# A change to a kernel

A Trainium2 kernel in raw Bass. Each change is traced through the code before it is run; then its result is given, and at the end why.

## The inputs

From the reference program:

~~~python
D_MODEL = 1024
BATCH = 1
SEQ = 256
DEPTH = 2
HEAD_DIM = 64
S5_WIDTH = D_MODEL // 4
S5_GROUP = 16
S5_GROUPS = S5_WIDTH // S5_GROUP
S5_STATE = 64
MOBA_WIDTH = 3 * D_MODEL // 8
MOBA_HEADS = MOBA_WIDTH // HEAD_DIM
GDN_WIDTH = 3 * D_MODEL // 8
GDN_HEADS = GDN_WIDTH // HEAD_DIM
MIX_WIDTH = S5_WIDTH + MOBA_WIDTH + GDN_WIDTH
IN_SIZES = (S5_WIDTH, MOBA_WIDTH, MOBA_WIDTH, MOBA_WIDTH,
            GDN_WIDTH, GDN_WIDTH, GDN_WIDTH, GDN_WIDTH, GDN_HEADS, GDN_HEADS)
IN_COLS = sum(IN_SIZES)
MOBA_BLOCK = 256
MOBA_TOPK = 3
MOBA_QBLOCK = 32
GDN_CHUNK = 64
CONV_WIDTH = 4
D_FF = 7 * D_MODEL // 2
N_EXPERTS = 8
TOP_K = 2
N_DENSE = (DEPTH + 1) // 2
N_MOE = DEPTH // 2
DEEPNORM_ALPHA = (2 * DEPTH) ** 0.25
DEEPNORM_BETA = (8 * DEPTH) ** -0.25
LN_EPS = 1e-5
RMS_EPS = 1e-6
kernel_name = "hymba_s5_moba_gdn_deepnorm_moe"
F32 = jnp.float32
~~~

The reference program's inputs, by name, type and shape:

~~~text
x: float32 [1, 256, 1024]
w_in: float32 [2, 1024, 2956]
w_out: float32 [2, 1024, 1024]
s5_lam_re: float32 [2, 16, 64]
s5_lam_im: float32 [2, 16, 64]
s5_log_dt: float32 [2, 16]
s5_b_re: float32 [2, 16, 64, 16]
s5_b_im: float32 [2, 16, 64, 16]
s5_c_re: float32 [2, 16, 16, 64]
s5_c_im: float32 [2, 16, 16, 64]
s5_d: float32 [2, 16, 16]
s5_glu_w: float32 [2, 256, 256]
s5_glu_b: float32 [2, 256]
gdn_conv_w: float32 [2, 4, 1152]
gdn_a_log: float32 [2, 6]
gdn_dt_bias: float32 [2, 6]
gdn_norm_w: float32 [2, 64]
ln1_g: float32 [2, 1024]
ln1_b: float32 [2, 1024]
ln2_g: float32 [2, 1024]
ln2_b: float32 [2, 1024]
ffn_w_gate: float32 [1, 1024, 3584]
ffn_w_up: float32 [1, 1024, 3584]
ffn_w_down: float32 [1, 3584, 1024]
moe_router: float32 [1, 1024, 8]
moe_w_gate: float32 [1, 8, 1024, 3584]
moe_w_up: float32 [1, 8, 1024, 3584]
moe_w_down: float32 [1, 8, 3584, 1024]
~~~

## The kernel

This version passes the check below. Parts that the changes do not touch are left out, as marked.

~~~python
from contextlib import ExitStack
import numpy as np
import concourse.bass as bass
from concourse import mybir
ALU = mybir.AluOpType
ACT = mybir.ActivationFunctionType
F32 = mybir.dt.float32
F32R = mybir.dt.float32r
I32 = mybir.dt.int32
U32 = mybir.dt.uint32
AX_X = mybir.AxisListType.X
P = 128
D = 1024
T = 256
L = 2
NB = T // P
KT = D // P
S5W, MBW, GDW = 256, 384, 384
HD = 64
NH = 6
CH = 64
NC = T // CH
ST = 8
FF = 3584
FC = FF // 512
NE = 8
ROWS = 17 * P
FILLS = 2 * 17 - 1
ALPHA = float((2 * L) ** 0.25)
SCALE = HD ** -0.5
NEG = -1.0e30
C_U, C_Q, C_K, C_V = 0, 256, 640, 1024
C_G, C_Z = 1408, 2560
IN_COLS = 2956
ZAB = IN_COLS - C_Z
WIN = [(0, 512), (512, 512), (1024, 384), (1408, 512), (1920, 512), (2432, 524)]
SLOT = KT * 524
SLOTS = 4
PIECE = 2048
RAWS, PARTS = 7, 3
TOKENS_AT = 16
SEQ = [(w, 0, p) for w in "GU" for p in range(2)]
# ... lines 43 to 45 left out
AT = {key: r for r, key in enumerate(SEQ)}
NP = len(SEQ)
OPENING = SEQ[0:4]
ROUND = SEQ[4:NP - 2] + [(w, FC, p) for w in "GU" for p in range(2)] + SEQ[NP - 2:]
LAST = SEQ[4:]
# ... lines 51 to 54 left out
CO = {n: 128 * i for i, n in enumerate(_names)} | {n: 128 * len(_names) + 64 * i for i, n in enumerate(_halves)}
C_REV = 128 * len(_names) + 64 * len(_halves)
C_EPS6, C_EPS5, C_HPI, C_ONE = C_REV + 8, C_REV + 9, C_REV + 10, C_REV + 11
CW = C_REV + 12
# ... lines 59 to 63 left out
    def put(name, v):
        n = CH if name in _halves else P
        c[:, CO[name]:CO[name] + n] = v
# ... lines 67 to 87 left out
PO, PW = {}, 0
# ... lines 89 to 92 left out
A_XT, A_SLOTS = 0, KT * T
A_ZS = A_SLOTS + SLOTS * SLOT
A_ZF = A_ZS + 12544
A_PHASE = A_ZF + 9248
ARENA = A_PHASE + 2 * ST * T
A_RAW = A_SLOTS
A_XS = A_RAW + RAWS * PIECE
A_HI = A_XS + 2 * D * NB
A_LO = A_HI + PARTS * PIECE
A_HT = A_LO + PARTS * PIECE
A_SG = A_HT + 4096
A_H = A_SG + 1024
A_PK = A_H + 1024
assert A_PK + 1024 <= A_PHASE
O_BP, O_CP, O_M, O_S = 0, 2304, 4352, 8448
O_PT = 4352
O_LA, O_U = 0, 1536
O_DT, O_T, O_A, O_MM = 0, 768, 1536, 2304
O_SQ, O_RN = 512, 2816
assert O_MM + 2 * 768 <= 2 * ST * T
O_Y, O_SIG = 11264, 12032
O_QKV, O_Z = 0, 2304
O_UT, O_QKM, O_MV, O_CIN, O_GW = 3072, 3584, 5120, 5888, 8736
O_KV, O_KG, O_KD, O_UP, O_WT, O_VP, O_O, O_ST = 3072, 4608, 5376, 6144, 6912, 7680, 8448, 3072
def build(nc, x_in, w_in, w_out, consts, params, s5_b, glu_w, ln, wg, wu, wd, mg, mu, md, zeros, xg_rows, y_rows, out):
    ctx = ExitStack()
    with ctx:
        def sb(name, cols, dt=F32):
            return ctx.enter_context(nc.sbuf_tensor(name, [P, cols], dt))
        sems = {}
        def sem(name):
            sems[name] = ctx.enter_context(nc.semaphore(name))
            return sems[name]
        arena = sb("arena", ARENA)
        arena_at = nc.sbuf_base - 4 * ARENA
        def parts(name, at, cols):
            return nc.alloc_sbuf_tensor_at(name, [P, cols], F32R, offset=arena_at + 4 * at)
# ... lines 130 to 141 left out
        ps = ctx.enter_context(nc.psum_tensor("ps", [P, 8, 512], F32))
        def C(name, rows=slice(0, P)):
            return cst[rows, CO[name]:CO[name] + (CH if name in _halves else P)]
        ident = C("ident")
        def slot(s):
            return arena[:, A_SLOTS + s * SLOT:A_SLOTS + (s + 1) * SLOT]
        def zs(o, n):
            return arena[:, A_ZS + o:A_ZS + o + n]
        def zf(o, n):
            return arena[:, A_ZF + o:A_ZF + o + n]
# ... lines 152 to 170 left out
        def by_pair(t, o):
            return t[:, o:o + 12 * CH].rearrange("p (i c) -> p i c", i=12)
        def kk_col(i):
            return P * (i % 4 if i < 6 else i % 2 if i < 8 else i - 8)
        def chunk_rows(c):
            return slice(CH * c, CH * (c + 1))
        OWN_BANK, CROSS_BANK = (3, 6, 1), (2, 5, 0)
        def crossed(i):
            return i % 4 < 2
        def turned_rows(i, c):
            return chunk_rows(1 - c if crossed(i) else c)
        def both_banks(g):
            own, cross = OWN_BANK[g], CROSS_BANK[g]
            return ps[:, cross:own + 1:own - cross, 0:128].rearrange("p k (i c) -> p k i c", i=2)
        def by_two(t):
            return t.rearrange("p (k i) c -> p k i c", i=2)
        U = by_pair(arena, A_ZS + O_U)
        dt_, Tm, A = by_pair(phase, O_DT), by_pair(phase, O_T), by_pair(phase, O_A)
        M = [by_pair(phase, O_MM), by_pair(phase, O_MM + 12 * CH)]
        tg = A
        LA = zs(O_LA, 24 * CH).rearrange("p (i w c) -> p i w c", i=12, w=2)
        kv = zf(O_KV, 1536).rearrange("p (w b n) -> p w b n", w=2, b=2)
        kg = zf(O_KG, 768).rearrange("p (b n) -> p b n", b=2)
        kd = zf(O_KD, 768).rearrange("p (b n) -> p b n", b=2)
        up = zf(O_UP, 768).rearrange("p (b n) -> p b n", b=2)
        wT = zf(O_WT, 768).rearrange("p (j t) -> p j t", j=3)
        w_by_chunk = zf(O_WT, 768).rearrange("p (g c s) -> p c g s", g=6, c=2)
        vp = zf(O_VP, 768).rearrange("p (b n) -> p b n", b=2)
        o = zf(O_O, 768).rearrange("p (b n) -> p b n", b=2)
        S = zf(O_ST, 384).rearrange("p (j e) -> p j e", j=3)
        osq = up
        raw = [arena[:, A_RAW + PIECE * i:A_RAW + PIECE * (i + 1)] for i in range(RAWS)]
        hi = [parts(f"hi{i}", A_HI + PIECE * i, PIECE) for i in range(PARTS)]
        lo = [parts(f"lo{i}", A_LO + PIECE * i, PIECE) for i in range(PARTS)]
        xs = [parts(f"xs{i}", A_XS + NB * D * i, NB * D) for i in range(2)]
        xs_x = [t[:, :].rearrange("p (k t) -> p k t", k=KT) for t in xs]
        hT_d = [[parts(f"hTd{i}{q}", A_HT + 2048 * i + 1024 * q, 1024) for q in range(2)] for i in range(2)]
        hT_e = [[parts(f"hTe{i}{q}", (A_HT, A_HT + 1024, A_PK)[i] + 512 * q, 512) for q in range(2)] for i in range(3)]
        ye = arena[:, A_HT + 2048:A_HT + 2048 + D]
        xg_in = arena[:, A_HT + 3072:A_HT + 3072 + D]
        pick = score_rows[:, 2 * D:2 * D + T].rearrange("p (b s) -> p b s", b=2)
        y_in, y_in2 = (arena[:, a:a + 4 * D].rearrange("p (b k d) -> p b k d", b=2, k=2) for a in (A_XS, A_RAW))
        last_y = [parts(f"last_y{q}", a, D) for q, a in enumerate((A_HT + 1024, A_H))]
        pickT = parts("pickT", A_SG + 512, T)
        xg = [parts(f"xg{q}", A_XT + D * q, D) for q in range(2)]
        sg = arena[:, A_SG:A_SG + 1024]
        hh = arena[:, A_H:A_H + 1024]
        def sm(a, n):
            return small[:, a:a + n]
        ab = sm(0, 24).rearrange("p (b c) -> p b c", b=2)
        xx, l1, beta, g_i, gsum = sm(24, 12), sm(36, 12), sm(48, 12), sm(60, 12), sm(72, 48)
        eg, ekl, eS, rsum, rinv = sm(120, 12), sm(132, 12), sm(144, 24), sm(180, 12), sm(192, 12)
        nmax, ss = sm(204, 12), sm(216, 12)
        stats, mvar, rstd = sm(228, 12), sm(240, 2), sm(242, 1)
        nA = sm(244, 12)
        row_sum, neg_mean = rt[:, 140:141], rt[:, 141:142]
        std = sb("std", 4)
        gbh = sb("gbh", 4)
        def by_bh(t):
            return t.rearrange("p (r j b) -> p b j r", r=2, j=3)
        slot_loaded = [sem(f"slot_loaded_{s}") for s in range(SLOTS)]
        raw_loaded = [sem(f"raw_loaded_{s}") for s in range(RAWS)]
        hi_ready, lo_ready, piece_used = sem("hi_ready"), sem("lo_ready"), sem("piece_used")
        wo_used = sem("wo_used")
        x_loaded = [sem(f"x_loaded_{b}") for b in range(NB)]
        half_loaded = sem("half_loaded")
        cst_loaded, par_loaded, b_loaded, glu_loaded, ln_loaded = (
            sem(n) for n in ("cst_loaded", "par_loaded", "b_loaded", "glu_loaded", "ln_loaded"))
        ident_loaded, tail_loaded = sem("ident_loaded"), sem("tail_loaded")
        x_ready, xt_psum, xt_act, xt_dve = (sem(n) for n in ("x_ready", "xt_psum", "xt_act", "xt_dve"))
        proj_psum, proj_evac = sem("proj_psum"), sem("proj_evac")
        s5_step, s5_reduced, s5_sines = sem("s5_step"), sem("s5_reduced"), sem("s5_sines")
        phase_ready, c_ready = sem("phase_ready"), sem("c_ready")
        s5_params = sem("s5_params")
        bu_psum, bu_used, states_ready = sem("bu_psum"), sem("bu_used"), sem("states_ready")
        y_psum, y_sum, y_gelu, glu_psum, glu_sig = (sem(n) for n in ("y_psum", "y_sum", "y_gelu", "glu_psum",
                                                                      "glu_sig"))
        glu_bias = sem("glu_bias")
        sc_psum, sc_evac, sc_max, sc_exp, sc_norm = (sem(n) for n in ("sc_psum", "sc_evac", "sc_max", "sc_exp",
                                                                       "sc_norm"))
        pt_psum, pt_evac, pv_psum, pv_evac = (sem(n) for n in ("pt_psum", "pt_evac", "pv_psum", "pv_evac"))
        conv_done, silu_done, sq_done = sem("conv_done"), sem("silu_done"), sem("sq_done")
        nrm_psum, nrm_ln, nrm_ready, qk_ready = (sem(n) for n in ("nrm_psum", "nrm_ln", "nrm_ready", "qk_ready"))
        conv_v = sem("conv_v")
        m0_ready = sem("m0_ready")
        gate_in, gate_ln, beta_exp, g_ready, tg_ready = (sem(n) for n in ("gate_in", "gate_ln", "beta_exp",
                                                                            "g_ready", "tg_ready"))
        nA_exp = sem("nA_exp")
        gs_psum, gs_evac, gs_dve, gs_exp = (sem(n) for n in ("gs_psum", "gs_evac", "gs_dve", "gs_exp"))
        gb_psum, dt_exp = sem("gb_psum"), sem("dt_exp")
        kv_psum, kv_evac = sem("kv_psum"), sem("kv_evac")
        kk_psum, la_ready, m_ready = sem("kk_psum"), sem("la_ready"), sem("m_ready")
        u_ready, t_psum, t_ready = sem("u_ready"), sem("t_psum"), sem("t_ready")
        a_psum, a_evac, xy_psum, xy_used = (sem(n) for n in ("a_psum", "a_evac", "xy_psum", "xy_used"))
        up_psum_, up_evac, w_psum, w_evac = (sem(n) for n in ("up_psum", "up_evac", "w_psum", "w_evac"))
        s_zero, ws_psum, qs_psum, vp_ready, su_psum, s_ready, qs_used = (
            sem(n) for n in ("s_zero", "ws_psum", "qs_psum", "vp_ready", "su_psum", "s_ready", "qs_used"))
        av_psum, o_ready, o_sq, o_ss, o_std, og_ready = (
            sem(n) for n in ("av_psum", "o_ready", "o_sq", "o_ss", "o_std", "og_ready"))
        ot_psum, mix_ready = sem("ot_psum"), sem("mix_ready")
        res_psum, ln_var, ln_std = sem("res_psum"), sem("ln_var"), sem("ln_std")
        xs_hi, xs_lo = sem("xs_hi"), sem("xs_lo")
        gate_silu, h_ready, ht_psum, ht_hi, ht_lo, down_part = (
            sem(n) for n in ("gate_silu", "h_ready", "ht_psum", "ht_hi", "ht_lo", "down_part"))
        lg_psum, gate_exp_in, gate_exp, sel_ready, pos_psum, route_ready = (
            sem(n) for n in ("lg_psum", "gate_exp_in", "gate_exp", "sel_ready", "pos_psum", "route_ready"))
        xg_zeroed, rows_ready, x_scattered, x_scaled, xg_loaded = (
            sem(n) for n in ("xg_zeroed", "rows_ready", "x_scattered", "x_scaled", "xg_loaded"))
        xg_psum, xg_hi, xg_lo = (sem(n) for n in ("xg_psum", "xg_hi", "xg_lo"))
        ye_ready, y_stored, y_all = sem("ye_ready"), sem("y_stored"), sem("y_all")
        pick_ready, rows2_ready, more_added = sem("pick_ready"), sem("rows2_ready"), sem("more_added")
# ... lines 282 to 288 left out
        def at(i, each, n):
            return n if i is None else i * each + (each + n)
        def by_block(q, l=0):
            return ps[:, q if l else (4, 3, 0, 1)[q], :].rearrange("p (k t) -> p k t", k=4)
        AFTER_H = [AT["G", 1, 0]] + [AT["D", j - 1, 0] for j in range(1, FC)]
        def h_bank(j):
            return 4 if j else 0
        class Order:
            def __init__(self, eng, s):
                self.eng, self.s, self.n = eng, s, 0
            def __call__(self, ins):
                ins.then_inc(self.s, 1)
                self.n += 1
            def wait(self):
                if self.n:
                    self.eng.wait_ge(self.s, self.n)
            def then(self, ins):
                self(ins)
                self.wait()
        def in_chunk(l, c):
            c0, n = WIN[c]
            return w_in[l].rearrange("(k p) n -> p k n", p=P)[:, :, c0:c0 + n], KT * n
        def tall(w, j):
            return w.rearrange("(k p) n -> p k n", p=P)[:, 4 * j:4 * (j + 1), :]
        def piece(wg_, wu_, wd_, r):
            w, j, p = SEQ[r] if isinstance(r, int) else r
            if w == "D":
                return wd_.rearrange("(k p) n -> p k n", p=P)[:, 4 * j + 2 * p:4 * j + 2 * p + 2, :]
            return (wg_ if w == "G" else wu_).rearrange("(k p) f -> p k f", p=P)[:, 4 * p:4 * p + 4,
                                                                                 512 * j:512 * (j + 1)]
        def tiles_of(t, w):
            return t[:, 0:PIECE].rearrange("p (k n) -> p k n", k=2 if w == "D" else 4)
        def turned_in(j):
            return 2 if j % FC == 0 else j % 2
        def slot_wide(s, n=512):
            return slot(s)[:, 0:KT * n].rearrange("p (k n) -> p k n", k=KT)
        def slot_tall(s):
            return slot(s)[:, 0:4096].rearrange("p (k n) -> p k n", k=4)
        block = ctx.enter_context(nc.Block())
        @block.sync
        def _(sp):
            def load_mixer(l):
                for c in range(8):
                    if c >= SLOTS:
                        sp.wait_ge(proj_psum, 13 * l + ((2, 4, 6, 8), (3, 5, 6, 8))[l][c - SLOTS])
                    elif l and c < 3:
                        sp.wait_ge(lo_ready, (NP - 4, NP - 2, NP)[c])
                    elif l:
                        sp.wait_ge(piece_used, AT["U", FC - 1, 1] + 1)
                    if l == 0 and c == 0:
                        first, rest = slice(0, 2 * P), slice(2 * P, 4 * P)
                        sp.dma_start(slot_wide(0)[:, :, first], in_chunk(0, 0)[0][:, :, first]).then_inc(half_loaded, 16)
                        sp.dma_start(slot_wide(0)[:, :, rest], in_chunk(0, 0)[0][:, :, rest])\
                            .then_inc(slot_loaded[0], 16)
                        continue
                    dst, src = (slot_wide(c % SLOTS, WIN[c][1]), in_chunk(l, c)[0]) if c < 6 else \
                        (slot_tall(c % SLOTS), tall(w_out[l], c - 6))
                    sp.dma_start(dst, src).then_inc(slot_loaded[c % SLOTS], 16)
            def first_pieces(l, *w):
                for r in range(RAWS):
                    if r < 4:
                        sp.wait_ge(proj_psum, 13 * l + (10, 10, 13, 13)[r])
                    elif r < 6:
                        sp.wait_ge(wo_used, l + 1)
                    else:
                        sp.wait_ge(res_psum, 4 * (l + 1))
                    sp.dma_start(tiles_of(raw[r], SEQ[r][0]), piece(*w, r)).then_inc(raw_loaded[r], 16)
            def expert_weights(e):
                return [w[0, bass.ds(e, 1)].rearrange("one a b -> (one a) b") for w in (mg, mu, md)]
            def next_piece(r, *w):
                if r != RAWS + 1:
                    sp.wait_ge(lo_ready, r - RAWS + 1 + (r == RAWS))
                sp.dma_start(tiles_of(raw[r % RAWS], SEQ[r][0]), piece(*w, r)).then_inc(raw_loaded[r % RAWS], 16)
            def expert_piece(i, r, own, following):
                w, j, p = (OPENING + ROUND)[r] if r < NP + R0 else ROUND[r - NP - R0]
                later = r >= NP + R0 or j == FC
                if r != RAWS + 1:
                    sp.wait_ge(lo_ready, at(i, NP, r - RAWS + 1 + (r == RAWS)))
                sp.dma_start(tiles_of(raw[r % RAWS], w), piece(*(following if later else own), (w, j % FC, p)))\
                    .then_inc(raw_loaded[r % RAWS], 16)
            def tokens_of(i, turned=None):
                rows = xg_rows[bass.ds(i * P, P), :] if not isinstance(i, int) else xg_rows[i * P:(i + 1) * P, :]
                if turned is not None:
                    sp.wait_ge(xg_psum, turned)
                sp.dma_start(xg_in, rows).then_inc(xg_loaded, 16)
            def stream(first):
                with sp.Fori(first, first + NE - 1) as i:
                    own, following = expert_weights(i - first), expert_weights(i - (first - 1))
                    for r in range(RAWS, NP + RAWS):
                        expert_piece(i, r, own, following)
                        if r == TOKENS_AT:
                            tokens_of(i + 1, i + 1)
                last, own = first + NE - 1, expert_weights(NE - 1)
                for r in range(RAWS, NP):
                    sp.wait_ge(lo_ready, at(last, NP, r - RAWS + 1))
                    w = LAST[r - R0][0]
                    sp.dma_start(tiles_of(raw[r % RAWS], w), piece(*own, LAST[r - R0])).then_inc(raw_loaded[r % RAWS], 16)
                    if r == TOKENS_AT:
                        tokens_of(last + 1, last + 1)
# ... lines 388 to 416 left out
            for c in range(2):
                own = slice(512 * c, 512 * (c + 1))
                sp.wait_ge(out_ready, 2 + c)
                sp.dma_start(out[0, P:T, own], x[:, 1, own]).then_inc(out_stored, 16)
            sp.wait_ge(out_stored, 16 * 3)
        def phase_table(eng, step, l):
# ... lines 423 to 458 left out
        def _(pool):
# ... lines 460 to 466 left out
            for l in range(L):
# ... lines 468 to 471 left out
                for g in range(3):
                    pool.wait_ge(la_ready, 3 * l + g + 1)
                    ij = slice(4 * g, 4 * g + 4)
                    ins = pool.tensor_tensor(M[1][:, ij, :], LA[:, ij, 1, :],
                                             C("lv1").unsqueeze(1).to_broadcast([P, 4, CH]), ALU.mult)
# ... lines 477 to 529 left out
            def high_part(i, r):
                act.wait_ge(raw_loaded[r % RAWS], at(i, 16 * NP // RAWS, 16 * (r // RAWS + 1)))
                if i is not None or r >= PARTS:
                    act.wait_ge(piece_used, at(i, NP, r - PARTS + 1))
                af(hi[r % PARTS][:, :], raw[r % RAWS], ACT.Copy).then_inc(hi_ready, 1)
            def tokens_high(n):
                act.wait_ge(xg_psum, n)
                af(xg[0][:, :], ps[:, 2:4, :].rearrange("p a n -> p (a n)"), ACT.Copy).then_inc(xg_hi, 1)
# ... lines 538 to 554 left out
                def turned(j):
                    act.wait_ge(ht_psum, at(i, FC, j + 1))
                    af(hT_e[turned_in(j)][0][:, :], ps[:, 6, :], ACT.Copy).then_inc(ht_hi, 1)
# ... lines 558 to 593 left out
            def experts(first):
                second = first > 0
                if second:
                    expert(first, OPENING, 0, True)
                with act.Fori(first, first + NE - 1) as i:
                    expert(i, ROUND, R0, True, second)
                if not second:
                    act.wait_ge(pick_psum, 1)
                    af(pickT[:, :], ps[:, 7, 0:T], ACT.Copy).then_inc(pickT_ready, 1)
                expert(first + NE - 1, LAST, R0, False, second, not second)
# ... lines 604 to 617 left out
                def evac(n, *pairs):
                    act.wait_ge(proj_psum, 13 * l + n + 1)
                    for k, (dst, src, *what) in enumerate(pairs):
                        ins = af(dst, src, *(what or (ACT.Copy,)))
                        if k == len(pairs) - 1:
                            ins.then_inc(proj_evac, 1)
                        else:
                            step(ins)
# ... lines 626 to 685 left out
                def probabilities(*heads):
                    for h in heads:
                        act.wait_ge(pt_psum, NH * l + h + 1)
                        af(pT[:, h, :], ps[:, (7, 4)[h % 2], 0:384], ACT.Copy).then_inc(pt_evac, 1)
                def keys_values(w):
                    for q, n in enumerate((512, 256)):
                        act.wait_ge(kv_psum, 4 * l + 2 * w + q + 1)
                        af(zf(O_KV + 768 * w + 512 * q, n), ps[:, (4, 7)[q], 0:n], ACT.Copy).then_inc(kv_evac, 1)
# ... lines 694 to 727 left out
                def norm(n, blocks=range(NB)):
                    for b in blocks:
                        act.wait_ge(ln_var, NB * n + b + 1)
                        af(std[:, b:b + 1], mvar[:, 1:2], ACT.Sqrt, bias=cst[:, C_EPS5:C_EPS5 + 1])\
                            .then_inc(ln_std, 1)
                def row_copy(q):
                    b, k = q // 2, q % 2 * 4
                    act.wait_ge(xt_psum, 8 + 4 * l + q + 1)
                    af(xT[:, k:k + 4, b * P:(b + 1) * P], by_block(q, 1), ACT.Copy).then_inc(xt_act, 1)
                def high_x(q):
                    b, k = q // 2, q % 2 * 4
                    act.wait_ge(xt_psum, 4 * (n_x + 1) + q + 1)
                    af(xs_x[0][:, k:k + 4, b * P:(b + 1) * P], by_block(q, l), ACT.Copy).then_inc(xs_hi, 1)
# ... lines 741 to 796 left out
        def _(dve):
# ... lines 798 to 800 left out
            def pc(name, l, n):
                return par[:, PO[name] + l * n:PO[name] + (l + 1) * n]
            def s5_parameters():
                N = L * ST
# ... lines 805 to 856 left out
            def c_padded(l):
# ... lines 858 to 866 left out
                for half in range(2):
                    rows, own = slice(64 * half, 64 * half + 64), slice(16 * half, 16 * half + 16)
                    step(tt(c_mat[rows, :, 0, own], t[0][rows], t[1][rows], ALU.subtract))
                    ins = stt(c_mat[rows, :, 1, own], t[2][rows], -1.0, t[3][rows], ALU.mult, ALU.subtract)
                    if half == 0:
                        step(ins)
# ... lines 873 to 888 left out
            def convolve(l, first, channels=2):
                for c in range(first, first + channels):
                    for w in range(4):
                        tap(l, c, w)
            def s5_rotate(l, t):
                mt = halves[t]
                dve.wait_ge(bu_psum, 2 * l + t + 1)
                for a, bank in enumerate(((6, 0), (6, 2))[t]):
                    two = slice(4 * t + 2 * a, 4 * t + 2 * a + 2)
                    bu = ps[:, bank:bank + 2, :].rearrange("p j (r t) -> p j r t", r=2)
                    for k, table in enumerate((cos_t, sin_t)):
# ... lines 900 to 912 left out
            def s5_recur(l, t):
                mt = halves[t]
                for jj in range(4):
                    r0 = 16 * 20 + 8 * l + 4 * t + jj
                    rad = s5s[:, r0:r0 + 1].to_broadcast([P, T])
                    for k in range(2):
                        step(v_.tensor_tensor_scan(mt[2 * k + 1][:, jj * T:(jj + 1) * T], rad,
                                                   mt[2 * k][:, jj * T:(jj + 1) * T], 0.0, ALU.mult, ALU.add))
                step.wait()
            x3 = xx.rearrange("p (b h) -> p b h", b=2)
            def gates_in(l):
                dve.wait_ge(proj_evac, 13 * l + 12)
                step(ts(ab[:, :, 6:12], ab[:, :, 6:12], -80.0, None, ALU.max))
                step.then(tt(x3, ab[:, :, 0:6], pc("dtb", l, NH).unsqueeze(1).to_broadcast([P, 2, NH]), ALU.add))
                step.wait()
                stt(l1, xx, -1.0, xx, ALU.mult, ALU.max).then_inc(gate_in, 1)
            def s5_turn(l, t):
                mt = halves[t]
                if t == 0:
                    dve.wait_ge(phase_ready, l + 1)
                cs, sn = (a[:, 4 * t:4 * t + 4, :].rearrange("p j t -> p (j t)") for a in (cos_t, sin_t))
                step(tt(mt[0], mt[1], cs, ALU.mult))
                step.then(stt(mt[2], mt[3], -1.0, sn, ALU.mult, ALU.mult))
                if t:
                    gates_in(l)
                step(tt(mt[1], mt[1], sn, ALU.mult))
                tt(mt[3], mt[3], cs, ALU.mult).then_inc(states_ready, 1)
# ... lines 940 to 959 left out
            def x_transposed(n, banks):
                for q in range(2, 4):
                    dve.wait_ge(xt_psum, 4 * n + q + 1)
                    v_.tensor_copy(xT[:, 2 * q:2 * q + 2, :], ps[:, banks[q], :]).then_inc(xt_dve, 1)
            def low_part(i, r):
                dve.wait_ge(hi_ready, at(i, NP, r + 1))
                tt(lo[r % PARTS][:, :], raw[r % RAWS], hi[r % PARTS][:, :].bitcast(F32), ALU.subtract)\
                    .then_inc(lo_ready, 1)
            def tokens_low(n):
                dve.wait_ge(xg_hi, n)
                tt(xg[1][:, :], ps[:, 2:4, :].rearrange("p a n -> p (a n)"), xg[0][:, :].bitcast(F32), ALU.subtract)\
                    .then_inc(xg_lo, 1)
# ... lines 972 to 989 left out
                def turned(j):
                    dve.wait_ge(ht_hi, at(i, FC, j + 1))
                    tt(hT_e[turned_in(j)][1][:, :], ps[:, 6, :], hT_e[turned_in(j)][0][:, :].bitcast(F32), ALU.subtract)\
                        .then_inc(ht_lo, 1)
# ... lines 994 to 1015 left out
            def experts(first):
                if first:
                    expert(first, OPENING, 0, True)
                with dve.Fori(first, first + NE - 1) as i:
                    expert(i, ROUND, R0, True)
                expert(first + NE - 1, LAST, R0, False, first == 0)
                if first == 0:
                    v_.memset(m2, 0.0).then_inc(y_all, 1)
            for l in range(L):
# ... lines 1025 to 1075 left out
                for q in range(2):
                    own = slice(6 * q, 6 * q + 6)
                    dve.wait_ge(dt_exp, 2 * l + q + 1)
                    step(tt(dt_[:, own, :], dt_[:, own, :], beta[:, own].unsqueeze(2).to_broadcast([P, 6, CH]), ALU.mult))
                step.wait()
                idb = C("idc").unsqueeze(1).to_broadcast([P, 4, CH])
                for g, filled in enumerate((2, 3, 3)):
                    dve.wait_ge(kk_psum, 3 * l + filled)
                    ij = slice(4 * g, 4 * g + 4)
                    for bank, i0, n in (((3, 0, 4),), ((6, 4, 2), (1, 6, 2)), ((7, 8, 4),))[g]:
                        ins = tt(LA[:, i0:i0 + n], ps[:, bank, 0:P * n].rearrange("p (i w c) -> p i w c", i=n, w=2),
# ... lines 1087 to 1097 left out
                for g in range(3):
                    if g == 2:
                        dve.wait_ge(y_psum, l + 1)
                        for f in range(2):
# ... lines 1102 to 1105 left out
                            else:
                                step.then(stt_out)
                    ij = slice(4 * g, 4 * g + 4)
                    dve.wait_ge(m0_ready, 3 * l + g + 1)
                    own, other = slice(4 * g + 2, 4 * g + 4), slice(4 * g, 4 * g + 2)
                    tt(U[:, own, :], idb[:, 0:2], M[0][:, own, :], ALU.subtract).then_inc(u_ready, 1)
                    dve.wait_ge(t_psum, 3 * l + g + 1)
                    tt(Tm[:, ij, :], idb, ps[:, (3, 6, 7)[g], 0:256].rearrange("p (i c) -> p i c", i=4),
# ... lines 1114 to 1116 left out
                def by_decay(dst, by):
                    h4 = "p (j r d) -> p j r d"
                    for b in range(NB):
                        step(tt(dst[:, b, :].rearrange(h4, j=3, r=2), kv[:, 0, b, :].rearrange(h4, j=3, r=2),
                                by_bh(by)[:, b].unsqueeze(3).to_broadcast([P, 3, 2, HD]), ALU.mult))
                for v in range(5):
                    for g in range(3):
                        n = 3 * v + g
                        i4 = slice(4 * g, 4 * g + 4)
                        dve.wait_ge(xy_psum, 15 * l + n + 1)
                        if v < 4:
# ... lines 1128 to 1131 left out
                        else:
                            own, other = slice(4 * g + 2, 4 * g + 4), slice(4 * g, 4 * g + 2)
                            step(tt(U[:, own, :], U[:, own, :],
                                    ps[:, OWN_BANK[g], 384:512].rearrange("p (i c) -> p i c", i=2), ALU.subtract))
                            step.wait()
# ... lines 1137 to 1156 left out
                def mixed(b):
                    dve.wait_ge(ot_psum, NB * l + b + 1)
                    v_.tensor_copy(xT[:, 5:8, b * P:(b + 1) * P],
                                   ps[:, 3 + b, 0:384].rearrange("p (j t) -> p j t", j=3)).then_inc(mix_ready, 1)
                for n in range(NC):
                    b, c = divmod(n, 2)
                    rows = slice(64 * c, 64 * c + 64)
                    dve.wait_ge(up_evac, NB * (l + 1))
                    dve.wait_ge(ws_psum, NC * l + n + 1)
                    tt(vp[rows, b, :], up[rows, b, :], ps[rows, 3, 0:384], ALU.subtract).then_inc(vp_ready, 1)
                    dve.wait_ge(qs_psum, NC * l + n + 1)
                    for r in range(2 if n < NC - 1 else 0):
                        hr = slice(64 * r, 64 * r + 64)
                        by = eS.rearrange("p (c r j b) -> p c b r j", c=2, r=2, j=3)[hr, c, b, r]
                        step(tt(S[hr, :, hr], S[hr, :, hr], by.unsqueeze(2).to_broadcast([64, 3, HD]), ALU.mult))
# ... lines 1172 to 1177 left out
                    for r in range(2 if n < NC - 1 else 0):
                        hr = slice(64 * r, 64 * r + 64)
                        tt(S[hr, :, hr], S[hr, :, hr],
                           ps[hr, 6, 0:384].rearrange("p (j e) -> p j e", j=3)[:, :, hr], ALU.add)\
# ... lines 1182 to 1211 left out
                def xs_low(q):
                    part, own = slice(q % 2 * 4, q % 2 * 4 + 4), slice(q // 2 * P, (q // 2 + 1) * P)
                    dve.wait_ge(xs_hi, 4 * l + q + 1)
                    tt(xs_x[1][:, part, own], by_block(q, l), xs_x[0][:, part, own].bitcast(F32), ALU.subtract)\
                        .then_inc(xs_lo, 1)
                norm(2 * l, (0, 1, 2, 5), lambda q: dve.wait_ge(res_psum, 4 * l + q + 1),
# ... lines 1218 to 1227 left out
            def r8(a, n=16):
                return rt[:, a:a + n].rearrange("p (b e) -> p b e", b=2)
# ... lines 1230 to 1233 left out
            def b8(a):
                return a.unsqueeze(2).to_broadcast([P, 2, NE])
            dve.wait_ge(lg_psum, 1)
            step.then(v_.tensor_copy(lg, ps[:, 0, 0:16].rearrange("p (b e) -> p b e", b=2)))
            def first_max(src, m, one_hot):
                step.then(v_.tensor_reduce(m, src, AX_X, ALU.max))
                step.then(tt(t8, src, b8(m), ALU.is_equal))
                step.then(tt(t8, t8, rev, ALU.mult))
                step.then(v_.tensor_reduce(g1, t8, AX_X, ALU.max))
                step.then(tt(one_hot, rev, b8(g1), ALU.is_equal))
# ... lines 1244 to 1291 left out
            tt(hT_e[turned_in(0)][1][:, :], ps[:, 6, :], hT_e[turned_in(0)][0][:, :].bitcast(F32), ALU.subtract)\
                .then_inc(ht_lo, 1)
            comb_last, own = rt[:, 114:116], rt[:, 116:118]
            step(tt(own, oh1[:, :, NE - 1], g1, ALU.mult))
            step(tt(comb_last, oh2[:, :, NE - 1], g2, ALU.mult))
            for k, r_ in enumerate((r1, r2)):
                step.then(ts(rt[:, 118 + 2 * k:120 + 2 * k], r_, -float(P * (NE - 1)), None, ALU.add))
                step(ts(rt[:, 122 + 2 * k:124 + 2 * k], r_, float(P * NE), float(2 * P * NE), ALU.is_lt, ALU.mult))
            step.then(tt(comb_last, comb_last, own, ALU.add))
            for b in range(NB):
                step.then(ts(pick[:, b, :], C("iota"), rt[:, 118 + b:119 + b], None, ALU.is_equal))
# ... lines 1303 to 1350 left out
            for c in range(2):
                own = slice(512 * c, 512 * (c + 1))
                stt(x[:, 1, own], x[:, 1, own], rstd, lnrow[:, 1, own], ALU.mult, ALU.add).then_inc(out_ready, 1)
        @block.tensor
        def _(pe):
            mm, tr = nc.tensor.matmul, nc.tensor.transpose
            def chunk(l, c):
                pe.wait_ge(slot_loaded[c % SLOTS], 16 * (2 * l + c // SLOTS + 1))
            def transpose_x(n, banks, blocks=range(NB)):
                for b in blocks:
                    if n:
                        pe.wait_ge(x_ready, NB * (n - 1) + b + 1)
                    else:
                        pe.wait_ge(x_loaded[b], 16)
                    for k in range(KT):
                        if n:
                            dst = by_block(2 * b + k // 4, n > 1)[:, k % 4, :]
                        else:
                            c0 = (k % 2) * T + b * P
                            dst = ps[:, banks[k // 2], c0:c0 + P]
                        ins = tr(dst, x[:, b, k * P:(k + 1) * P], ident)
                        if k % 4 == 3 if n else b and k % 2:
                            ins.then_inc(xt_psum, 1)
                if n == 0:
                    pe.wait_ge(xt_act, 2)
                    pe.wait_ge(xt_dve, 2)
            def features(bank, col, w, c0, last=None):
                for k in range(KT):
                    ins = mm(ps[:, bank, col:col + T], w[:, k, c0:c0 + P], xT[:, k, :], start=(k == 0),
                             stop=(k == KT - 1))
                return ins
            def tokens(bank, n, w, c0, b):
                for k in range(KT):
                    ins = mm(ps[:, bank, 0:n], xT[:, k, b * P:(b + 1) * P], w[:, k, c0:c0 + n], start=(k == 0),
                             stop=(k == KT - 1))
                return ins
            PRODUCTS = ((0, hi), (1, hi), (0, lo))
            def tokens_turned(n, loaded):
                pe.wait_ge(xg_loaded, loaded)
                if n is not None:
                    pe.wait_ge(xg_lo, n)
                for k in range(KT):
                    ins = tr(ps[:, 2 + k // 4, (k % 4) * P:(k % 4 + 1) * P], xg_in[:, k * P:(k + 1) * P], ident)
                ins.then_inc(xg_psum, 1)
            def inward(w, j, p, r, b, nb, tok, nt):
                for k in range(4):
                    kk = 4 * p + k
                    for n, (a, part) in enumerate(PRODUCTS):
                        ins = mm(ps[:, (4 if w == "G" else 4 + nb) + b, :],
                                 tok[a][:, kk * nt + b * P:kk * nt + (b + 1) * P],
                                 tiles_of(part[r % PARTS], w)[:, k, :], start=(kk == 0 and n == 0),
                                 stop=(kk == KT - 1 and n == 2))
                return ins
            def outward(j, p, r, b, c, hT):
                for q in range(2):
                    h0 = 512 * b + P * (2 * p + q)
                    for n, (a, part) in enumerate(PRODUCTS):
                        ins = mm(ps[:, 2 * b + c, :], hT[a][:, h0:h0 + P],
                                 tiles_of(part[r % PARTS], "D")[:, q, 512 * c:512 * (c + 1)],
                                 start=(j == 0 and p == 0 and q == 0 and n == 0),
                                 stop=(j == FC - 1 and p == 1 and q == 1 and n == 2))
                return ins
# ... lines 1413 to 1463 left out
                def turn(j):
                    pe.wait_ge(h_ready, at(i, FC, j + 1))
                    pe.wait_ge(ht_lo, at(i, FC, j))
                    for q in range(4):
                        ins = tr(ps[:, 6, q * P:(q + 1) * P], hh[:, q * P:(q + 1) * P], ident)
                    ins.then_inc(ht_psum, 1)
                for r, (w, j, p) in enumerate(entries, r0):
                    pe.wait_ge(lo_ready, at(i, NP, r + 1))
                    if (w, p) == ("G", 0):
                        if j % FC == 0:
                            pe.wait_ge(xg_hi, i + 1 + j // FC)
                            pe.wait_ge(xg_lo, i + 1 + j // FC)
                        pe.wait_ge(gate_silu, at(i, FC, j))
                    if (w, p) == ("U", 0):
                        pe.wait_ge(h_ready, at(i, FC, j))
                    if (w, p) == ("D", 0):
                        pe.wait_ge(ht_lo, at(i, FC, j + 1))
                    if w != "D":
                        ins = inward(w, j, p, r, 0, 1, xg, P)
                    else:
                        for c in range(2):
                            ins = outward(j, p, r, 0, c, hT_e[turned_in(j)])
                            if (j, p, c) == (FC - 1, 1, 0):
                                ins.then_inc(down_part, 1)
                    ins.then_inc(piece_used, 1)
                    if (w, p) == ("D", 0) and (more or j < FC - 1):
                        turn(j + 1)
                    if (w, j, p) == ("U", FC - 1, 0) and more:
                        tokens_turned(i + 1, i * 16 + 32)
                if entries is OPENING:
                    turn(0)
            def experts(first):
                if first:
                    expert(first, OPENING, 0, True)
                with pe.Fori(first, first + NE - 1) as i:
                    expert(i, ROUND, R0, True)
                if first == 0:
                    pe.wait_ge(pick_ready, 2)
                    for b in range(NB):
                        ins = tr(ps[:, 7, b * P:(b + 1) * P], pick[:, b, :], ident)
                    ins.then_inc(pick_psum, 1)
                expert(first + NE - 1, LAST, R0, False)
            pe.wait_ge(ident_loaded, 16)
            for l in range(L):
                w = [slot_wide(c % SLOTS, WIN[c][1]) for c in range(len(WIN))]
                if l == 0:
                    transpose_x(0, (0, 1, 6, 7))
                    pe.wait_ge(half_loaded, 16)
                else:
                    transpose_x(2, None, (0,))
                    chunk(l, 2)
                    pe.wait_ge(xt_act, 4)
                    tokens(6, 384, w[2], 0, 0).then_inc(proj_psum, 1)
                    transpose_x(2, None, (1,))
                    pe.wait_ge(xt_act, 5)
                    pe.wait_ge(xt_dve, 3)
                    chunk(l, 0)
                features(4, 0, w[0], 0)
                features(4, T, w[0], P).then_inc(proj_psum, 1)
                if l == 0:
                    chunk(l, 0)
                features(5, 0, w[0], 2 * P)
                features(5, T, w[0], 3 * P).then_inc(proj_psum, 1)
                chunk(l, 1)
                features(2, 0, w[1], 0)
                features(2, T, w[1], P).then_inc(proj_psum, 1)
                features(3, 0, w[1], 2 * P)
                features(3, T, w[1], 3 * P).then_inc(proj_psum, 1)
                def s5_in(t):
                    for r in range(2):
                        for jj, bank in enumerate(((6, 7, 0, 1), (6, 7, 2, 3))[t]):
                            rows = slice(32 * jj, 32 * jj + 32)
                            ins = mm(ps[:, bank, r * T:(r + 1) * T], b_mat[rows, t, r, :], uT[rows, t, :], start=True,
                                     stop=True)
                    ins.then_inc(bu_psum, 1)
                pe.wait_ge(b_loaded, 16 * (l + 1))
                pe.wait_ge(proj_evac, 14 * l + 1)
                s5_in(0)
                pe.wait_ge(proj_evac, 14 * l + 2)
                if l == 0:
                    chunk(l, 2)
                    tokens(4, 384, w[2], 0, 0).then_inc(proj_psum, 1)
                tokens(5, 384, w[2], 0, 1).then_inc(proj_psum, 1)
                chunk(l, 3)
                pe.wait_ge(bu_used, 2 * l + 1)
                features(6, 0, w[3], 0)
                features(6, T, w[3], P).then_inc(proj_psum, 1)
                features(7, 0, w[3], 2 * P)
                features(7, T, w[3], 3 * P).then_inc(proj_psum, 1)
                pe.wait_ge(proj_evac, 13 * l + 6)
                for h in range(NH):
                    bank = (2, 3, 0, 1, 4, 5)[h]
                    j, rows = h // 2, slice(64 * (h % 2), 64 * (h % 2) + 64)
                    mm(ps[:, bank, 0:P], qkm[rows, j, 0:P], qkm[rows, 3 + j, 0:P], start=True, stop=True)
                    mm(ps[:, bank, P:3 * P], qkm[rows, j, P:T], qkm[rows, 3 + j, :], start=True, stop=True)\
                        .then_inc(sc_psum, 1)
                pe.wait_ge(proj_evac, 13 * l + 8)
                pe.wait_ge(sc_evac, NH * l + 2)
                s5_in(1)
                chunk(l, 4)
                pe.wait_ge(sc_evac, NH * l + 4)
                features(0, 0, w[4], 0)
                features(0, T, w[4], P).then_inc(proj_psum, 1)
                features(1, 0, w[4], 2 * P)
# ... lines 1568 to 1590 left out
                for jb in range(6):
                    j, b = divmod(jb, 2)
                    for r in range(2):
                        i = 6 * r + jb
                        rows = slice(64 * r, 64 * r + 64)
                        for c in range(2):
                            toks = slice(b * P + c * CH, b * P + (c + 1) * CH)
                            ins = mm(ps[chunk_rows(c), 3 if i < 4 else 6 if i < 6 else 1 if i < 8 else 7, kk_col(i):kk_col(i) + P]
                                     .rearrange("p (w s) -> p w s", w=2), qkv[rows, 3 + j, toks],
# ... lines 1600 to 1602 left out
                def s5_out(f):
                    for k, r in enumerate((0, 1, 0, 1)):
                        for q in range(4):
                            ins = mm(ps[32 * q:32 * q + 32, 4, f * T:(f + 1) * T], c_mat[:, 4 * f + q, r, :],
                                     halves[f][k][:, q * T:(q + 1) * T], start=(k == 0), stop=(k == 3))
                    return ins
                def turned_m(g):
                    pe.wait_ge(m0_ready, 3 * l + g + 1)
                    for i in (2, 0, 3, 1):
                        for c in range(2):
                            rows = chunk_rows(c)
                            if crossed(i):
                                mm(ps[chunk_rows(1 - c), (2, 5, 1)[g], i * CH:(i + 1) * CH], C("idc", rows),
                                   M[0][rows, 4 * g + i, :], start=True, stop=True)
                            ins = mm(ps[rows, (3, 6, 7)[g], i * CH:(i + 1) * CH], M[0][rows, 4 * g + i, :],
                                     C("idc", rows), start=True, stop=True)
                    ins.then_inc(t_psum, 1)
# ... lines 1620 to 1628 left out
                def probabilities(*heads):
                    for h in heads:
                        if h == 0:
                            pe.wait_ge(sc_norm, 2 * (l + 1))
                            pe.wait_ge(t_ready, 3 * (l + 1))
                        elif h == 1:
                            pe.wait_ge(y_sum, l + 1)
                        else:
                            pe.wait_ge(pt_evac, NH * l + h - 1)
                        for q in range(3):
                            ins = tr(ps[:, (7, 4)[h % 2], q * P:(q + 1) * P], sc[:, h, q * P:(q + 1) * P], ident)
                        ins.then_inc(pt_psum, 1)
                def attention():
                    pe.wait_ge(pt_evac, NH * (l + 1))
                    for h in range(NH):
                        j, rows = h // 2, slice(64 * (h % 2), 64 * (h % 2) + 64)
                        bank, c0 = ((4, 0), (4, T), (7, 0))[j]
                        vc = slice(h * HD, (h + 1) * HD)
                        mm(ps[rows, bank, c0:c0 + P], mv[:, 0, vc], pT[:, h, 0:P], start=True, stop=True)
                        mm(ps[rows, bank, c0 + P:c0 + T], mv[:, 0, vc], pT[:, h, P:2 * P], start=True, stop=False)
                        ins = mm(ps[rows, bank, c0 + P:c0 + T], mv[:, 1, vc], pT[:, h, 2 * P:3 * P], start=False,
                                 stop=True)
                    ins.then_inc(pv_psum, 1)
                def keys_values(w):
                    if w:
                        pe.wait_ge(silu_done, 3 * (l + 1))
                        pe.wait_ge(kv_evac, 4 * l + 2)
                    else:
                        pe.wait_ge(pv_evac, l + 1)
                    for n in range(6):
                        b, j = divmod(n, 3)
                        ins = tr(ps[:, (4, 7)[n // 4], (n % 4) * P:(n % 4 + 1) * P],
                                 qkv[:, 3 + 3 * w + j, b * P:(b + 1) * P], ident)
                        if n in (3, 5):
                            ins.then_inc(kv_psum, 1)
# ... lines 1664 to 1678 left out
                def product_x(g, i):
                    bank, c0 = (CROSS_BANK if crossed(i) else OWN_BANK)[g], (i % 2) * CH
                    for c in range(2):
                        mine = turned_rows(i, c)
                        mm(ps[chunk_rows(c), bank, c0:c0 + CH], U[mine, i, :], A[mine, i, :], start=True, stop=True)
                def product_y(g, i):
                    c0 = 256 + (i % 4) * CH
                    for c in range(2):
                        mine = turned_rows(i, c)
                        ins = mm(ps[mine, OWN_BANK[g], c0:c0 + CH], A[mine, i, :], U[mine, i, :], start=True, stop=True)
                    return ins
                def turned_back(g, i):
                    c0 = (i % 2) * CH
                    for c in range(2):
                        mine, dst = turned_rows(i, c), ps[chunk_rows(c), CROSS_BANK[g], c0:c0 + CH]
                        mm(dst, C("nidc", mine), U[mine, i, :], start=True, stop=False)
                        ins = mm(dst, A[mine, i, :], U[mine, i, :], start=False, stop=True)
                    return ins
# ... lines 1697 to 1766 left out
                def project(k, bank_at, first, final):
                    b, c = divmod(bank_at, 2)
                    return mm(ps[:, (0, 1, 2, 5)[bank_at], :], xT[:, k, b * P:(b + 1) * P],
                              wo[k // 4][:, k % 4, 512 * c:512 * (c + 1)], start=first, stop=final)
                def turned_o(b):
                    pe.wait_ge(og_ready, NB * l + b + 1)
                    for j in range(3):
                        ins = tr(ps[:, 3 + b, j * P:(j + 1) * P], o[:, b, j * P:(j + 1) * P], ident)
                    ins.then_inc(ot_psum, 1)
                pe.wait_ge(s_zero, l + 1)
                for n in range(NC):
                    b, c = divmod(n, 2)
                    rows = slice(64 * c, 64 * c + 64)
                    toks = slice(n * CH, (n + 1) * CH)
                    if n:
                        pe.wait_ge(s_ready, 2 * ((NC - 1) * l + n))
# ... lines 1783 to 1833 left out
            def first_inward(r, b):
                pe.wait_ge(lo_ready, NP + r + 1)
                pe.wait_ge(xs_lo, 4 + 2 * b + SEQ[r][2] + 1)
                return inward(*SEQ[r], r, b, NB, xs, T)
# ... lines 1838 to 1886 left out
def tiles(a):
    return np.moveaxis(a.reshape(*a.shape[:-1], a.shape[-1] // P, P), -1, 0)
def kernel(x, w_in, w_out, s5_lam_re, s5_lam_im, s5_log_dt, s5_b_re, s5_b_im, s5_c_re, s5_c_im, s5_d, s5_glu_w,
# ... lines 1890 to 1897 left out
    G, N, Q = 16, 64, 16
# ... lines 1899 to 1928 left out
    for name in order:
        a = np.ascontiguousarray(arr[name])
        sent[f"in_{name}"] = a
        args.append(nc.dram_tensor(f"in_{name}", a.shape, mybir.dt.from_np(a.dtype), kind="ExternalInput").ap())
    for name in ("xg_rows", "y_rows"):
        args.append(nc.dram_tensor(name, (ROWS, D), F32, kind="Internal").ap())
    out = nc.dram_tensor("out_0", (1, T, D), F32, kind="ExternalOutput").ap()
# ... lines 1936 to 1939 left out
~~~

## The check

Each version is built for the chip and then run in the instruction-level simulator with its race detector on. The run must end, and the outputs must be finite and agree with the reference within bounds. A version can fail by a data race, a semaphore race, a deadlock, NaN or inf, wrong values, a read of memory that it has not written, or a refusal by the build. The simulator fills memory that was never written with NaN and refuses most reads of bytes that still belong to an earlier tile. The race detector takes semaphore waits and drains, with what follows from them, as order. Queue order serves between TensorE's matmuls and transposes, except in the row-tile case below; on another engine it does not order a compute instruction's write after an earlier compute instruction's read, whatever the distance. It also counts as data races, when nothing orders them, two engines on one PSUM bank and 32-partition quadrant, reads included; two matmuls from different row tiles of one tiling mode into one bank and quadrant; and two Pool instructions in which different Q7 cores both read or both write the same 16 partitions, the cores being counted from each operand's start partition. A wait on an engine's compute instruction covers its earlier compute instructions. Most reads of SBUF or PSUM bytes last written under another tensor's name are refused, padding included.

## Change 1, to the kernel above

~~~diff
--- before.py
+++ after.py
@@ -233,7 +233,7 @@
         hi_ready, lo_ready, piece_used = sem("hi_ready"), sem("lo_ready"), sem("piece_used")
         wo_used = sem("wo_used")
         x_loaded = [sem(f"x_loaded_{b}") for b in range(NB)]
-        half_loaded = sem("half_loaded")
+        quarter_loaded, half_loaded = sem("quarter_loaded"), sem("half_loaded")
         cst_loaded, par_loaded, b_loaded, glu_loaded, ln_loaded = (
             sem(n) for n in ("cst_loaded", "par_loaded", "b_loaded", "glu_loaded", "ln_loaded"))
         ident_loaded, tail_loaded = sem("ident_loaded"), sem("tail_loaded")
@@ -336,8 +336,11 @@
                     elif l:
                         sp.wait_ge(piece_used, AT["U", FC - 1, 1] + 1)
                     if l == 0 and c == 0:
-                        first, rest = slice(0, 2 * P), slice(2 * P, 4 * P)
-                        sp.dma_start(slot_wide(0)[:, :, first], in_chunk(0, 0)[0][:, :, first]).then_inc(half_loaded, 16)
+                        rest = slice(2 * P, 4 * P)
+                        for q in range(2):
+                            own = slice(q * P, (q + 1) * P)
+                            sp.dma_start(slot_wide(0)[:, :, own], in_chunk(0, 0)[0][:, :, own])\
+                                .then_inc((quarter_loaded, half_loaded)[q], 16)
                         sp.dma_start(slot_wide(0)[:, :, rest], in_chunk(0, 0)[0][:, :, rest])\
                             .then_inc(slot_loaded[0], 16)
                         continue
@@ -1508,7 +1511,7 @@
                 w = [slot_wide(c % SLOTS, WIN[c][1]) for c in range(len(WIN))]
                 if l == 0:
                     transpose_x(0, (0, 1, 6, 7))
-                    pe.wait_ge(half_loaded, 16)
+                    pe.wait_ge(quarter_loaded, 16)
                 else:
                     transpose_x(2, None, (0,))
                     chunk(l, 2)
@@ -1519,6 +1522,8 @@
                     pe.wait_ge(xt_dve, 3)
                     chunk(l, 0)
                 features(4, 0, w[0], 0)
+                if l == 0:
+                    pe.wait_ge(half_loaded, 16)
                 features(4, T, w[0], P).then_inc(proj_psum, 1)
                 if l == 0:
                     chunk(l, 0)
~~~

### Trace

1. The diff, hunk by hunk.
   - Semaphore declarations: `half_loaded` stays and `quarter_loaded` is added beside it.
   - `load_mixer`, case `l == 0 and c == 0`: the DMA of columns 0:256 of slot 0 becomes two DMAs, columns 0:128 (increments `quarter_loaded`) and 128:256 (increments `half_loaded`). The `rest` DMA, columns 256:512, still increments `slot_loaded[0]`.
   - Tensor queue, l == 0: the wait before `features(4, 0, w[0], 0)` moves from `half_loaded` to `quarter_loaded`.
   - Tensor queue: a wait on `half_loaded` at 16 is added between the two `features` calls on bank 4, for l == 0 only.

2. Which bytes does each DMA write? `slot_wide(0)` is `slot(0)[:, 0:KT * 512]` viewed as [128, 8, 512]. For q = 0, `own` is 0:128; for q = 1, 128:256; `rest` is 256:512. The three column sets are disjoint and cover 0:512 in every k. The source `in_chunk(0, 0)[0]` has c0 = 0, n = 512, so it is w_in[0] as p, k, n with columns 0:512, sliced by the same `own`. Source and destination shapes are both [128, 8, 128]. Each name in the index is defined: `first` is removed, and `rest` no longer needs it.

3. Is either new DMA illegal? The partition is dim 0, the last dim is contiguous at 128 fp32 = 512 bytes, and the descriptor count is 128 × 8 = 1024 over 16 engines, 64 each, far below 65,535. The shape differs from the old one only in its run length. Both are plain fp32 copies on the SP queue.

4. Which columns does each matmul group read? `features(bank, col, w, c0)` reads `w[:, k, c0:c0 + P]` for k in 0..7.
   - `features(4, 0, w[0], 0)` reads columns 0:128: needs the first DMA; preceded by `pe.wait_ge(quarter_loaded, 16)`.
   - `features(4, T, w[0], P)` reads 128:256: needs the second; preceded by `pe.wait_ge(half_loaded, 16)`.
   - `features(5, 0, w[0], 2 * P)` and `3 * P` read 256:512: preceded by `chunk(0, 0)`, a wait on `slot_loaded[0]` at 16 * (0 + 0 + 1) = 16.
   The weights of a later matmul can be pulled ahead of running matmuls; could they pass the wait? The wait sits on the queue's sequencer before the second group is issued, so its first k = 0 operand is not dispatched until `half_loaded` is 16.

5. Can a count be met by mixed increments? `quarter_loaded` gets exactly one DMA of 16, `half_loaded` exactly one of 16. `(quarter_loaded, half_loaded)[q]` picks by q: 0 gives quarter, 1 gives half. The Trainium skill's DMA page says only the full 16 means all data landed and that two DMAs in flight on one semaphore can mix; here each has its own, so 16 on either can come only from its own transfer. `slot_loaded[0]` still gets 16 from `rest`, then 32 from c = 4, and so on, so `chunk` counts are unchanged.

6. Is slot 0 overwritten too early? At c = 4, l = 0, SP waits `proj_psum` ≥ 2, incremented by the bank-4 group's last matmul and then by the bank-5 group's. Both come after every read of slot 0. All three first loads were waited on by the tensor queue before those matmuls, so the reload is ordered after their writes too. The old code had the same chain through `half_loaded`; the new one needs `quarter_loaded` as well, and its wait stands before the first group.

7. Does another engine wait on `half_loaded` to mean columns 0:256? In the printed code only the tensor queue names it. The evacuation of bank 4 waits on `proj_psum`, which the second group increments once. An omitted SP, scalar or vector part would have no printed reason to read slot 0.

8. Bank 4: the first group uses columns 0:256, the second 256:512, each with `start=(k == 0)`. The second group's start clears the bank's bits, but the first group has finished its k = 7 by then. A wait between the two groups leaves their order and flags alone. Nothing reads bank 4 before `proj_psum` reaches 1.

9. Deadlock: SP issues the three loads with no wait ahead of them inside `load_mixer` for c = 0. The tensor queue's wait on `half_loaded` depends only on that DMA. For l = 1 neither wait is emitted, and the `if l == 0:` after `features(4, 0, ...)` sits at loop level, so layer 1 goes straight on after its `chunk(l, 0)`.

10. Does one more semaphore fit? The skill gives 256 per NeuronCore. The printed names, counted roughly: about 11 for slots and raw buffers, some 130 others, plus a few from left-out lines 282 to 288 and one per block item. That stays below the 256 on the core, of which some are reserved. `sem("quarter_loaded")` is a fresh name, and no SBUF is added.

11. Weighing: no read lacks a wait, each wait has one source, and no cycle appears. The riskiest new access is the read of columns 128:256 by `features(4, T, w[0], P)`, closed by `pe.wait_ge(half_loaded, 16)` directly ahead of it. The forecast is that the version passes.

Verdict before the run: it passes the check (chance of passing: 96 in 100).

### Result

The version passed the check. It also gave the right result on a Trainium2 chip.

## Why change 1 passed

A near version failed with a semaphore race:

~~~text
SemaphoreRace: PE (I-4992) waits for semaphore $117 half_loaded >= 16, which can be met by SP (I-78) (incremented it to 16) and also by SP (I-79) (incremented it to 32): on hardware the wait may pass after either.
~~~

From that version to this one:

~~~diff
--- before.py
+++ after.py
@@ -234,5 +234,5 @@
         wo_used = sem("wo_used")
         x_loaded = [sem(f"x_loaded_{b}") for b in range(NB)]
-        half_loaded = sem("half_loaded")
+        quarter_loaded, half_loaded = sem("quarter_loaded"), sem("half_loaded")
         cst_loaded, par_loaded, b_loaded, glu_loaded, ln_loaded = (
             sem(n) for n in ("cst_loaded", "par_loaded", "b_loaded", "glu_loaded", "ln_loaded"))
@@ -341,5 +341,5 @@
                             own = slice(q * P, (q + 1) * P)
                             sp.dma_start(slot_wide(0)[:, :, own], in_chunk(0, 0)[0][:, :, own])\
-                                .then_inc(half_loaded, 16)
+                                .then_inc((quarter_loaded, half_loaded)[q], 16)
                         sp.dma_start(slot_wide(0)[:, :, rest], in_chunk(0, 0)[0][:, :, rest])\
                             .then_inc(slot_loaded[0], 16)
@@ -1512,5 +1512,5 @@
                 if l == 0:
                     transpose_x(0, (0, 1, 6, 7))
-                    pe.wait_ge(half_loaded, 16)
+                    pe.wait_ge(quarter_loaded, 16)
                 else:
                     transpose_x(2, None, (0,))
@@ -1524,5 +1524,5 @@
                 features(4, 0, w[0], 0)
                 if l == 0:
-                    pe.wait_ge(half_loaded, 32)
+                    pe.wait_ge(half_loaded, 16)
                 features(4, T, w[0], P).then_inc(proj_psum, 1)
                 if l == 0:
~~~

Columns 0:256 of slot 0 now arrive by two DMAs that SP issues with no wait between them, and PE starts after the first. The easiest place to break is PE's first wait, ahead of `features(4, 0, w[0], 0)`. What keeps it right is `.then_inc((quarter_loaded, half_loaded)[q], 16)`. Each DMA has its own semaphore, so 16 on `quarter_loaded` can come only from columns 0:128 and 16 on `half_loaded` only from columns 128:256. The second wait stands directly before `features(4, T, w[0], P)`.

In the near version both DMAs incremented `half_loaded` and PE waited for 16, then 32. The message names the first wait: `half_loaded >= 16` can be met by SP I-78 or by SP I-79. The wait for 32 is not named, and it needs both transfers.

The rule comes from the message, and the Trainium skill's DMA page gives the mechanism. A DMA's engines finish independently, so increments of a later DMA can fill the count while part of the earlier one is missing. That page asks for one semaphore per in-flight slot. On a chip the near version could likely have fed the matmul stale weights; not run. The passing version ran correctly on a Trainium2 chip.

The trace in hindsight. The forecast was right. Step 5 decided it, with the reason that the near run confirms: separate semaphores, 16 from one transfer each. Step 4 matched each column range to its wait.

Step 7 is false in "only the tensor queue names it": SP's code names `half_loaded` too, in `.then_inc((quarter_loaded, half_loaded)[q], 16)`. PE is the only printed engine that waits on it. The same step's remark on omitted parts was a guess. Step 6 is false in "Both come after every read of slot 0": the bank-4 increment comes before the bank-5 groups read columns 256:512, and `chunk(l, 0)`, the wait for `rest`, also stands after it. Its conclusion stands, because SP waits for `proj_psum` ≥ 2, and the second increment follows all those reads and waits. Step 10's rough count holds: 128 printed names besides the 11 slot and raw ones, and the build accepted the total. On SP's side step 9 looked only inside `load_mixer`, with other SP lines left out; the run ended, which settles that doubt for this version.

To carry over. When one DMA is split into pieces that are waited on separately while all are in flight, check that each piece has its own semaphore; a lower count on a shared one does not show which piece has landed.
